# A change to a kernel

A Trainium2 kernel in Tile. Each change is traced through the code before it is run; then its result is given, and at the end why.

## The inputs

From the reference program:

~~~python
D_MODEL = 1024
BATCH = 1
SEQ = 256
DEPTH = 2
DEC_BATCH = 8
DEC_SEQ = 8
PAST_LEN = 2048
PAGE_SIZE = 128
MIX_W = D_MODEL
SSM_W = MIX_W // 2
SSM_P = 16
SSM_G = SSM_W // SSM_P
SSM_N = 64
ATTN_W = MIX_W - SSM_W
HEAD_DIM = 64
N_HEADS = ATTN_W // HEAD_DIM
N_KV = 2
GRP = N_HEADS // N_KV
KV_W = N_KV * HEAD_DIM
IN_W = SSM_W + ATTN_W + 2 * KV_W
WINDOW = 128
D_FF = 2816
PLE_DIM = 256
EPS = 1e-6
NEG_INF = -1e30
DT_MIN = 1e-3
DT_MAX = 1e-1
kernel_name = 'hymba_s5_swa_sink_macaron_step'
F32 = jnp.float32
_drawn_inputs = setup_inputs
def setup_inputs(seed: int = 0) -> dict:
    key = jax.random.key(seed)
    ks = iter(jax.random.split(key, 48))
    def nrm(shape, scale=1.0):
        return jax.random.normal(next(ks), shape, F32) * scale
    def gain(shape):
        return 1.0 + nrm(shape, 0.05)
    L = DEPTH
    inp = {}
    inp['x_prompt'] = nrm((BATCH, SEQ, D_MODEL))
    inp['x_sample'] = nrm((DEC_BATCH, DEC_SEQ, D_MODEL))
    inp['cache_k'] = nrm((L, DEC_BATCH, WINDOW, N_KV, HEAD_DIM))
    inp['cache_v'] = nrm((L, DEC_BATCH, WINDOW, N_KV, HEAD_DIM))
    inp['state_ssm_re'] = nrm((L, DEC_BATCH, SSM_G, SSM_N), 0.5)
    inp['state_ssm_im'] = nrm((L, DEC_BATCH, SSM_G, SSM_N), 0.5)
    inp['p_prompt'] = nrm((L, BATCH, SEQ, PLE_DIM))
    inp['p_sample'] = nrm((L, DEC_BATCH, DEC_SEQ, PLE_DIM))
    inp['ffn1_norm'] = gain((L, D_MODEL))
    inp['ffn1_w_gate'] = nrm((L, D_MODEL, D_FF), D_MODEL ** -0.5)
    inp['ffn1_w_up'] = nrm((L, D_MODEL, D_FF), D_MODEL ** -0.5)
    inp['ffn1_w_down'] = nrm((L, D_FF, D_MODEL), D_FF ** -0.5)
    inp['mix_norm'] = gain((L, D_MODEL))
    inp['w_in'] = nrm((L, D_MODEL, IN_W), D_MODEL ** -0.5)
    inp['ssm_lam_re'] = -0.5 + nrm((L, SSM_G, SSM_N), 0.01)
    inp['ssm_lam_im'] = jnp.pi * jnp.arange(SSM_N, dtype=F32) + nrm((L, SSM_G, SSM_N), 0.01)
    inp['ssm_log_dt'] = jax.random.uniform(next(ks), (L, SSM_G), F32, math.log(DT_MIN), math.log(DT_MAX))
    inp['ssm_b_re'] = nrm((L, SSM_G, SSM_N, SSM_P), (2 * SSM_P) ** -0.5)
    inp['ssm_b_im'] = nrm((L, SSM_G, SSM_N, SSM_P), (2 * SSM_P) ** -0.5)
    inp['ssm_c_re'] = nrm((L, SSM_G, SSM_P, SSM_N), (2 * SSM_N) ** -0.5)
    inp['ssm_c_im'] = nrm((L, SSM_G, SSM_P, SSM_N), (2 * SSM_N) ** -0.5)
    inp['ssm_d'] = nrm((L, SSM_W))
    inp['ssm_w_glu'] = nrm((L, SSM_W, SSM_W), SSM_W ** -0.5)
    inp['ssm_out_norm'] = gain((L, SSM_W))
    inp['attn_sinks'] = nrm((L, N_HEADS), 0.5)
    inp['attn_out_norm'] = gain((L, ATTN_W))
    inp['w_out'] = nrm((L, MIX_W, D_MODEL), MIX_W ** -0.5)
    inp['ffn2_norm'] = gain((L, D_MODEL))
    inp['ffn2_w_gate'] = nrm((L, D_MODEL, D_FF), D_MODEL ** -0.5)
    inp['ffn2_w_up'] = nrm((L, D_MODEL, D_FF), D_MODEL ** -0.5)
    inp['ffn2_w_down'] = nrm((L, D_FF, D_MODEL), D_FF ** -0.5)
    inp['ple_norm'] = gain((L, D_MODEL))
    inp['ple_w_gate'] = nrm((L, D_MODEL, D_MODEL), D_MODEL ** -0.5)
    inp['ple_w_proj'] = nrm((L, PLE_DIM, D_MODEL), PLE_DIM ** -0.5)
    inp['final_norm'] = gain((D_MODEL,))
    return inp
def setup_inputs(seed=0):
    import zlib
    import numpy as np
    out = dict(_drawn_inputs(seed))
    spreads = {}
    factors = {'ssm_lam_re': 17.569, 'attn_sinks': 3.283, 'ffn2_norm': 3.256, 'ple_norm': 32.742}
    for name, (base, spread) in spreads.items():
        noise = np.random.default_rng([zlib.crc32(name.encode()), seed]).standard_normal(out[name].shape)
        drawn = base * np.exp(spread * noise) if base else spread * noise
        out[name] = __import__('jax').numpy.asarray(drawn.astype(out[name].dtype))
    for name, factor in factors.items():
        out[name] = (out[name] * factor).astype(out[name].dtype)
    return out
~~~

## The kernel

This version passes the check below. Parts that the changes do not touch are left out, as marked.

~~~python
import math
from contextlib import ExitStack, nullcontext
import numpy as np
import concourse.bass as bass
import concourse.mybir as mybir
from concourse._compat import with_exitstack
from concourse.masks import make_identity
F32 = mybir.dt.float32
F32R = mybir.dt.float32r
AF = mybir.ActivationFunctionType
OP = mybir.AluOpType
AX = mybir.AxisListType
PSUM = bass.MemoryType.PSUM
DRAM = bass.MemoryType.DRAM
L = 2
P = 128
T = 320
TP = 256
D = 1024
KD = 8
FF = 22
HALVES = ((0, 12), (12, 22))
EPS = 1e-6
NC = 40
G = 32
NPRM = 44
SN = 107
STAT = (0, 107, 213)
PF = 2
WB = 4
MIXSEQ = 'w0 q0 p2 p3 u p8 e p9 v p4 i0 s0 p5 i1 r0 t0 s1 f0 x p6 i2 r1 w1 m0 f1 s2 p7 i3 r2 t1 m1 y0 f2 s3 z0 r3 y0 t2 m2 f3 z1 y0 w2 y1 m3 s4 z2 y1 f4 s5 y1 t3 w3 z3 m4 f5 y2 y2 z4 y2 y3 m5 y3 y3 a z5 z6 g0 g1 A0 n z7 A1 A2 S0 S1 S2 A3 S3'
ABUFS = {"s": 2, "p": 2, "qs": 1, "kc": 1, "vc": 1, "sx": 2, "pj": 1}
PBUFS = {"pa": 2, "pt": 3, "pc": 2, "po": 1}
KCUT = 7
NB = 32
NWARM = 14
LATER = 18
FAFTER = (5, 3, 4)
MAFTER = 2
PAFTER = 1
WTAG = ('pt', 'pt', 'pc', 'pc', 'po', 'pt', 'pc', 'pc')
@with_exitstack
def hybrid_step_kernel(ctx: ExitStack, tc, I, O):
    nc = tc.nc
    V, S, PE, PO = nc.vector, nc.scalar, nc.tensor, nc.gpsimd
    cpool = ctx.enter_context(tc.tile_pool(name="const", bufs=1))
    xpool = ctx.enter_context(tc.tile_pool(name="xres", bufs=1))
    wpool = ctx.enter_context(tc.tile_pool(name="wts", bufs=3))
    big = ctx.enter_context(tc.tile_pool(name="big", bufs=10))
    tab = ctx.enter_context(tc.tile_pool(name="tab", bufs=5))
    aux = ctx.enter_context(tc.tile_pool(name="aux", bufs=1))
    sm = ctx.enter_context(tc.tile_pool(name="small", bufs=1))
    pp_ = ctx.enter_context(tc.tile_pool(name="psum", bufs=1, space=PSUM))
    dram = ctx.enter_context(tc.tile_pool(name="scr", bufs=1, space=DRAM))
    uid = [0]
    def nm(s):
        uid[0] += 1
        return f"{s}_{uid[0]}"
    def bigt(shape, dt=F32):
        return big.tile(shape, dt, name=nm("big"), tag="big")
    def auxt(tag, shape):
        return aux.tile(shape, F32, name=nm(tag), tag=tag, bufs=ABUFS[tag])
    def pst(tag):
        return pp_.tile([P, 512], F32, name=nm(tag), tag=tag, bufs=PBUFS[tag])
    def pct():
        return pst("pc")[:, :T]
    def cp(out, in_):
        S.activation(out, in_, AF.Copy)
    xa = xpool.tile([P, 8, T], F32, name="xa")
    x = [xa[:, m, :] for m in range(8)]
    prm = cpool.tile([P, L * NPRM + 8], F32, name="prm")
    first = [wpool.tile([P, 1024], F32, name=nm("wr"), tag="wr", bufs=4) for _ in range(2)]
# ... lines 73 to 77 left out
        for raw, src in zip(first, firstw):
            headdma.append(nc.sync.dma_start(raw[:, 256 * q : 256 * q + 256],
                                             src[:, 256 * q : 256 * q + 256]).ins)
    zf = sm.tile([P, T], F32, name="zf", tag="ft", bufs=3)
    V.memset(zf, 0.0)
    zr_ = sm.tile([P, T], F32R, name="zr", tag="ft", bufs=3)
# ... lines 84 to 87 left out
    ident = cpool.tile([P, P], F32, name="ident")
    make_identity(nc, ident)
    ones = cpool.tile([P, 1], F32, name="ones")
    PO.memset(ones, 1.0)
    mhalf = cpool.tile([SN, 3], F32, name="mhalf")
    PO.memset(mhalf, -0.5)
    econ = cpool.tile([P, G], F32, name="econ")
    PO.memset(econ, math.e)
    maskp = cpool.tile([P, 384], F32, name="maskp")
    masks = cpool.tile([P, 384], F32, name="masks")
    sinkp = cpool.tile([P, L, 8], F32, name="sinkp")
    sinks = cpool.tile([P, L], F32, name="sinks")
    warm = cpool.tile([P, 1], F32, name="warm")
    S.activation(warm, ones, AF.Copy)
    GF1, GMIX, GF2, GPLE, GSSM, GATT, GDD = 0, 8, 16, 24, 32, 36, 40
    def gcol(l, off, m):
        c = l * NPRM + off + m
        return prm[:, c : c + 1]
# ... lines 106 to 135 left out
    lastdma = []
    def step(side):
        if side is not None:
            with tc.issue_after(lastwl[-1]), tc.issue_after(lastpool[-1]), tc.issue_after(lastdma[-1]):
                next(side, None)
    def wsplit(h, lo, raw, c):
        S.activation(h[:, c], raw[:, c], AF.Copy)
        lastwl.append(V.tensor_tensor(lo[:, c], raw[:, c], h[:, c].bitcast(F32),
                                      op=OP.subtract).ins)
    def wfetch():
        nxt = next(wsrc, None)
        if nxt is None:
            return
        src, n = nxt
        raw = wpool.tile([P, 1024], F32, name=nm("wr"), tag="wr", bufs=4)
        lastdma.append(nc.sync.dma_start(raw[:, :n], src).ins)
        h = wpool.tile([P, 1024], F32R, name=nm("wh"), tag="wh", bufs=WB)
        lo = wpool.tile([P, 1024], F32R, name=nm("wl"), tag="wl", bufs=WB)
        wsplit(h, lo, raw, slice(0, n))
        wready.append((h, lo))
    def wtake():
        while len(wready) < PF + 1:
            k = len(wready)
            wfetch()
            if len(wready) == k:
                break
        return wready.pop(0)
    waiting, held = [], []
    def mm3(ps, h, lo, off, pairs, start, stop):
        n = len(pairs)
        for k, (xh, xl) in enumerate(pairs):
            c = slice((off + k) * P, (off + k + 1) * P)
            with tc.issue_after(held[0]) if held else nullcontext():
                PE.matmul(ps, h[:, c], xh, start=start and k == 0, stop=False)
                PE.matmul(ps, h[:, c], xl, start=False, stop=False)
                mm = PE.matmul(ps, lo[:, c], xh, start=False, stop=stop and k == n - 1)
            if held:
                held[1] -= 3
# ... lines 174 to 180 left out
    class Norm:
        def __init__(self, nb, gain, split=True, pre=1.0):
            self.nb, self.gain, self.split, self.pre = nb, gain, split, pre
            self.acc = None
            self.sums = []
            self.h, self.l = [], []
        def add(self, m, src):
            if self.split:
                self.cut(m, src)
            self.stat(src, last=not self.split and m == self.nb - 1)
        def stat(self, src, mul=None, add=None, last=False):
            first = self.acc is None
            if first:
                self.acc = sm.tile([P, T], F32, name=nm("acc"), tag="acc", bufs=2)
            sq = self.acc if first else sm.tile([P, T], F32, name=nm("sq"), tag="sq", bufs=2)
            if mul is None:
                S.activation(sq, src, AF.Square, scale=self.pre)
            else:
                mul.tensor_tensor(sq, src, src, op=OP.mult)
            if last:
                self.sums.append(sq)
            elif not first:
                (add or V).tensor_tensor(self.acc, self.acc, sq, op=OP.add)
        def cut(self, m, src, scaled=None):
            if m % 4 == 0:
                self.h.append(bigt([P, 4, T], F32R))
                self.l.append(bigt([P, 4, T], F32R))
            h, lo = self.h[m // 4][:, m % 4, :], self.l[m // 4][:, m % 4, :]
            g = self.gain(m)
            if scaled is None:
                S.activation(h, src, AF.Copy, scale=g)
                V.scalar_tensor_tensor(lo, src, g, h.bitcast(F32), op0=OP.mult, op1=OP.subtract)
            else:
                V.scalar_tensor_tensor(src, src, g, scaled, op0=OP.mult, op1=OP.mult)
                S.activation(h, src, AF.Copy)
                V.tensor_tensor(lo, src, h.bitcast(F32), op=OP.subtract)
        def pairs(self):
            return [
                (self.h[m // 4][:, m % 4, :], self.l[m // 4][:, m % 4, :])
                for m in range(self.nb)
            ]
        def finish(self, then=None, hold=0):
            ps = pst("pa")
            for c, t0 in enumerate(STAT):
                sums = [self.acc] + self.sums
                for i, a in enumerate(sums):
                    mm = PE.matmul(ps[:SN, c : c + 1], a[:, t0 : t0 + SN], ones, start=i == 0,
                              stop=i == len(sums) - 1)
            ms = sm.tile([SN, 3], F32, name=nm("ms"), tag="ms", bufs=2)
            V.tensor_scalar(ms, ps[:SN, :3], 1.0 / (self.nb * P), EPS, op0=OP.mult, op1=OP.add)
            r4 = sm.tile([SN, 3], F32, name=nm("r4"), tag="r4", bufs=2)
            lastpool.append(PO.tensor_tensor(r4, ms, mhalf, op=OP.pow).ins)
            if then is None:
                return self.spread(r4)
            def later():
                pr = self.spread(r4)
                r = sm.tile([P, T], F32, name=nm("r"), tag="r", bufs=2)
                if self.pre == 1.0:
                    V.tensor_copy(r, pr)
                else:
                    V.tensor_scalar(r, pr, self.pre, None, op0=OP.mult)
                then(r)
            waiting.append([hold or LATER, later])
            if hold:
                held[:] = [mm.ins, hold]
        def spread(self, r4):
            pr = pst("pa")
            for c, t0 in enumerate(STAT):
                PE.transpose(pr[:, t0 : t0 + SN], r4[:, c : c + 1].to_broadcast([SN, P]),
                             ident[:SN, :SN])
            return pr[:, :T]
    def ffn(l, idx, pre, post, side=None, after=3, head=False):
# ... lines 253 to 255 left out
        def got(v):
            nonlocal r
            r = v
        if after < 5:
            S.activation(warm, pre.acc[:, 0:1], AF.Silu)
        for hi_, (m0, m1) in enumerate(HALVES):
            at = []
            def act(m, pg, pu):
                t = sm.tile([P, T], F32, name=nm("ft"), tag="ft", bufs=3)
                V.tensor_tensor(t, pg, r, op=OP.mult)
                S.activation(t, t, AF.Silu)
                a = sm.tile([P, T], F32, name=nm("fa"), tag="fa", bufs=2)
                V.tensor_tensor(a, pu, t, op=OP.mult)
                if (m - m0) % 2 == 0:
                    at.append(bigt([P, 2, 2, T], F32R))
                h, lo = at[-1][:, m % 2, 0, :], at[-1][:, m % 2, 1, :]
                S.activation(h, a, AF.Copy)
                V.tensor_tensor(lo, a, h.bitcast(F32), op=OP.subtract)
                step(side)
# ... lines 275 to 307 left out
            for mo in range(8):
# ... lines 309 to 313 left out
                t = sm.tile([P, T], F32, name=nm("fd"), tag="ft", bufs=3)
# ... lines 315 to 319 left out
    wb_d = [dram.tile([4, P, 1024], F32, name=f"wbd{l}") for l in range(L)]
    wc_d = [dram.tile([4, P, 1024], F32, name=f"wcd{l}") for l in range(L)]
    kt_d = [dram.tile([512, 240], F32, name=f"ktd{l}") for l in range(L)]
    tt_d = [dram.tile([P, 4096], F32, name=f"ttd{l}") for l in range(L)]
    gtab = []
    TWO_PI = 2.0 * math.pi
# ... lines 326 to 328 left out
    MAGIC = 12582912.0
    def st(name, shape=(P, G), bufs=1):
        return sm.tile(list(shape), F32, name=nm(name), tag=name, bufs=bufs)
    def cmul(orr, oi, ar, ai, br, bi, shape):
        t1 = st("cm1", (P, 4, G))
        t2 = st("cm2", (P, 4, G))
        n = shape[1]
        V.tensor_tensor(t1[:, :n], ar, br, op=OP.mult)
        V.tensor_tensor(t2[:, :n], ai, bi, op=OP.mult)
        V.tensor_tensor(orr, t1[:, :n], t2[:, :n], op=OP.subtract)
        t3 = st("cm3", (P, 4, G))
        t4 = st("cm4", (P, 4, G))
        V.tensor_tensor(t3[:, :n], ar, bi, op=OP.mult)
        V.tensor_tensor(t4[:, :n], ai, br, op=OP.mult)
        V.tensor_tensor(oi, t3[:, :n], t4[:, :n], op=OP.add)
    def powers(pr, pi):
        PO.memset(pr[:, 0, :], 1.0)
        PO.memset(pi[:, 0, :], 0.0)
        for m in (1, 2, 4):
            shp = [P, m, G]
            cmul(pr[:, m + 1 : 2 * m + 1, :], pi[:, m + 1 : 2 * m + 1, :],
                 pr[:, m : m + 1, :].to_broadcast(shp), pi[:, m : m + 1, :].to_broadcast(shp),
                 pr[:, 1 : m + 1, :], pi[:, 1 : m + 1, :], shp)
    def prep(l):
        yield
        lam = st("lam", (P, 3, G))
        nc.sync.dma_start(lam, I["lam"][l])
        lr, li, ld = lam[:, 0], lam[:, 1], lam[:, 2]
        bt = auxt("kc", [P, 2, G, 16])
        nc.sync.dma_start(bt, I["bt"][l])
        ct = auxt("vc", [P, 2, G, 16])
        nc.sync.dma_start(ct, I["ct"][l])
        pr, pi = st("pwr", (P, 9, G)), st("pwi", (P, 9, G))
        dt = st("dt")
        PO.tensor_tensor(dt, econ, ld, op=OP.pow)
        zr, zi = st("zr"), st("zi")
        PO.tensor_tensor(zr, lr, dt, op=OP.mult)
        PO.tensor_tensor(zi, li, dt, op=OP.mult)
        er = st("er")
        PO.tensor_tensor(er, econ, zr, op=OP.pow)
        yield
        if l == 0:
            zt = auxt("sx", [P, 4, 112])
# ... lines 372 to 385 left out
        V.tensor_scalar(zi, zi, 0.5, None, op0=OP.mult)
        h2 = st("h2")
        V.tensor_tensor(h2, zi, zi, op=OP.mult)
# ... lines 389 to 393 left out
        V.scalar_tensor_tensor(sn, sn, 1.0, zi, op0=OP.add, op1=OP.mult)
# ... lines 395 to 397 left out
        V.tensor_scalar(cs, cs, 1.0, None, op0=OP.add)
        t = st("pt")
        V.tensor_tensor(t, sn, sn, op=OP.mult)
# ... lines 401 to 404 left out
        V.scalar_tensor_tensor(us, sn, 2.0, cs, op0=OP.mult, op1=OP.mult)
# ... lines 406 to 425 left out
        V.tensor_tensor(t, uc, uc, op=OP.mult)
        V.tensor_tensor(er, us, us, op=OP.mult)
        V.tensor_tensor(t, t, er, op=OP.add)
# ... lines 429 to 450 left out
        am = st("am")
        V.tensor_scalar(am, pr[:, 1, :], -1.0, None, op0=OP.add)
        den, d2 = st("den"), st("d2")
        V.tensor_tensor(den, lr, lr, op=OP.mult)
        V.tensor_tensor(d2, li, li, op=OP.mult)
        V.tensor_tensor(den, den, d2, op=OP.add)
        V.reciprocal(den, den)
        qr, qi, q2 = st("qr"), st("qi"), st("q2")
        V.tensor_tensor(qr, am, lr, op=OP.mult)
        V.tensor_tensor(q2, pi[:, 1, :], li, op=OP.mult)
        V.tensor_tensor(qr, qr, q2, op=OP.add)
        V.tensor_tensor(qr, qr, den, op=OP.mult)
        V.tensor_tensor(qi, pi[:, 1, :], lr, op=OP.mult)
        V.tensor_tensor(q2, am, li, op=OP.mult)
        V.tensor_tensor(qi, qi, q2, op=OP.subtract)
        V.tensor_tensor(qi, qi, den, op=OP.mult)
        shb = [P, G, 16]
        bb = auxt("sx", [P, 2, G, 16])
        tb = auxt("s", [P, G, 16])
        qrb, qib = qr.unsqueeze(2).to_broadcast(shb), qi.unsqueeze(2).to_broadcast(shb)
        V.tensor_tensor(bb[:, 0], bt[:, 0], qrb, op=OP.mult)
        V.tensor_tensor(tb, bt[:, 1], qib, op=OP.mult)
        V.tensor_tensor(bb[:, 0], bb[:, 0], tb, op=OP.subtract)
        V.tensor_tensor(bb[:, 1], bt[:, 1], qrb, op=OP.mult)
        V.tensor_tensor(tb, bt[:, 0], qib, op=OP.mult)
        V.tensor_tensor(bb[:, 1], bb[:, 1], tb, op=OP.add)
        qb = auxt("sx", [P, 1088])
        bst = qb[:, 0:512].rearrange("p (g c) -> p g c", c=16)
        V.tensor_copy(bst[0:64], bb[0:64, 0])
        V.tensor_copy(bst[64:128], bb[64:128, 1])
        yield
        q = qb[:, 512:1088].rearrange("p (t k g) -> p t k g", t=2, k=9)
        prr, pir = st("prr", (P, 8, G)), st("pir", (P, 8, G))
        for k in range(8):
            cp(prr[:, 7 - k], pr[:, k])
            cp(pir[:, 7 - k], pi[:, k])
        V.tensor_copy(q[0:64, 0, 0:8], prr[0:64])
        V.tensor_copy(q[64:128, 0, 0:8], pir[64:128])
        V.tensor_scalar(q[0:64, 1, 0:8], pir[0:64], -1.0, None, op0=OP.mult)
        V.tensor_copy(q[64:128, 1, 0:8], prr[64:128])
        yield
        for gb in range(4):
            es = []
            for hf in range(2):
                gs = slice(gb * 8 + hf * 4, gb * 8 + hf * 4 + 4)
                e = auxt("s", [P, 4, 8, 16])
                e2 = auxt("p", [P, 4, 8, 16])
                sh = [P, 4, 8, 16]
                for i, o in ((0, e), (1, e2)):
                    V.tensor_tensor(
                        o,
                        q[:, i, 0:8, gs].rearrange("p k g -> p g k").unsqueeze(3).to_broadcast(sh),
                        bb[:, i, gs, :].unsqueeze(2).to_broadcast(sh), op=OP.mult)
                V.tensor_tensor(e, e, e2, op=OP.add)
                es.append(e)
            yield
            for hf in range(2):
                wst = auxt("p", [P, 4, P])
                pw = pst("pa")
                for g in range(4):
                    PE.transpose(pw[:, g * P : (g + 1) * P],
                                 es[hf][:, g].rearrange("p k q -> p (k q)"), ident)
                cp(wst, pw.rearrange("p (g c) -> p g c", g=4))
                nc.sync.dma_start(wb_d[l][gb][:, hf * 512 : hf * 512 + 512],
                                  wst.rearrange("p g c -> p (g c)"))
            yield
        qc = q
        V.tensor_copy(qc[0:64, 0], pr[0:64])
        V.tensor_scalar(qc[64:128, 0], pi[64:128], -1.0, None, op0=OP.mult)
        V.tensor_scalar(qc[0:64, 1], pi[0:64], -1.0, None, op0=OP.mult)
        V.tensor_scalar(qc[64:128, 1], pr[64:128], -1.0, None, op0=OP.mult)
        ktd = kt_d[l][:, 112:].rearrange("(p b q j) c -> j b p q c", b=2, q=4, j=4)
        pk = None
        for gb in range(4):
            cas = []
            for hf in range(2):
                gs = slice(gb * 8 + hf * 4, gb * 8 + hf * 4 + 4)
                ca = auxt("s", [P, 4, 9, 16])
                c2 = auxt("p", [P, 4, 9, 16])
                sh = [P, 4, 9, 16]
                for i, o in ((0, ca), (1, c2)):
                    V.tensor_tensor(
# ... lines 533 to 551 left out
            if gb % 2 == 1:
                if gb == 1:
                    kt2 = auxt("kc", [P, 2, 512])
                kt = kt2[:, gb // 2]
                cp(kt, pk)
                for j in range(4):
                    p0 = j * 32 + (j % 2) * 16
                    nc.sync.dma_start(ktd[j, gb // 2],
                                      kt[p0 : p0 + 16].rearrange("p (q c) -> p q c", c=P))
            yield
        src = kt_d[l].rearrange("(p g) c -> p g c", g=G)
        for i in range(8):
            dst = tt_d[l][i * 16 : i * 16 + 16, :].rearrange("p (g c) -> p g c", c=P)
            PO.dma_start(dst, src[:, :, (7 - i) * 16 : (7 - i) * 16 + P])
            if i % 4 == 3:
                yield
    def mix(l, pre, post):
        xs = pre.pairs()
        rr = []
        pend = []
        groups = [0]
        tabs = {}
        ud = dram.tile([4 * P, 8, NC], F32, name=f"ud{l}")
        def load(kind, gb):
            t = tabs[kind, gb] = tab.tile([P, 8, P], F32, name=nm(kind), tag="tab")
            src = {"wb": wb_d[l][gb], "wc": wc_d[l][gb], "tt": tt_d[l][:, gb * 1024 : (gb + 1) * 1024]}
            nc.sync.dma_start(t.rearrange("p g c -> p (g c)"), src[kind])
        for gb in range(4):
            load("wb", gb)
        u2 = bigt([P, 4, 8, NC])
        U = bigt([P, G, NC])
        Vt = bigt([P, G, NC])
        qT = bigt([P, 4, T])
        kv = []
        def proj(m):
            h, lo = wtake()
            ps = pct() if m in (0, 1, 4, 5, 6, 7) else pst("pt")[:, :T]
            mm3(ps, h, lo, 0, xs, True, True)
            pend.append((m, ps))
            groups[0] += 1
            if groups[0] == MAFTER:
                pre.finish(rr.append)
            drain()
        def proj2(m):
            w = [wtake(), wtake()]
            ps = [pct(), pct()]
            for k0, k1 in ((0, KCUT), (KCUT, 8)):
                for p, (wh, wl) in zip(ps, w):
                    mm3(p, wh, wl, k0, xs[k0:k1], k0 == 0, k1 == 8)
            pend.extend(((m, ps[0]), (m + 1, ps[1])))
            groups[0] += 2
            if groups[0] == MAFTER:
                pre.finish(rr.append)
            drain()
        def drain(need=None):
            if need is not None and not rr and any(m == need for m, _ in pend):
                waiting.pop(0)[1]()
            while rr and pend:
                evac(*pend.pop(0))
        def evac(m, ps):
            r = rr[0]
            if m < 4:
                V.tensor_tensor(u2[:, m].rearrange("p j c -> p c j"),
                                ps.rearrange("p (c j) -> p c j", j=8),
                                r.rearrange("p (c j) -> p c j", j=8), op=OP.mult)
            elif m < 8:
                V.tensor_tensor(qT[:, m - 4, :], ps, r, op=OP.mult)
            else:
                t = sm.tile([P, T], F32, name=nm("kv"), tag=f"kv{m}", bufs=1)
                V.tensor_tensor(t, ps, r, op=OP.mult)
                PO.dma_start(O["kvT"][l, m - 8], t)
                kv.append(t)
        behind = []
        def shuffle(k):
            for gb in range(4):
                drain(gb)
                nc.sync.dma_start(ud[gb * P : gb * P + P], u2[:, gb])
            src = ud.rearrange("(g p) j c -> j p g c", p=16)
            for j in range(8):
                nc.sync.dma_start(U[j * 16 : j * 16 + 16], src[j])
        def chunk_in(gb):
            pv = pst("pa")
            for g in range(8):
                for e in range(0, P, 64):
                    mm = PE.matmul(pv[e : e + 64, g * NC : (g + 1) * NC],
                                   tabs["wb", gb][:, g, e : e + 64], U[:, gb * 8 + g, :],
                                   start=True, stop=True)
            behind[:] = [mm.ins]
            cp(Vt[:, gb * 8 : gb * 8 + 8, :], pv[:, : 8 * NC].rearrange("p (g c) -> p g c", g=8))
        gr, gi, ect, est, dec = gtab[l]
        H = bigt([P, G, NC])
        fin = st("fin", (P, G, 9))
        h0 = st("h0", (P, G, 8))
        nc.sync.dma_start(h0, I["h0"][l])
        PO.memset(H[:, :, 0:1], 0.0)
        S.activation(H[:, :, NB:NC], h0, AF.Copy)
        def rotate(gb):
            gs = slice(gb * 8, gb * 8 + 8)
            v = Vt[:, gs, 0:NB]
            c, z = ect[:, gs], est[:, gs]
            tg = auxt("s", [P, 3, 8, NB])
            t, w, g = tg[:, 0], tg[:, 1], tg[:, 2]
            def turn(src):
                V.tensor_tensor(t, src, c, op=OP.mult)
                V.tensor_tensor(w[0:64], src[64:128], z[64:128], op=OP.mult)
                V.tensor_tensor(w[64:128], src[0:64], z[0:64], op=OP.mult)
            turn(v)
            V.tensor_tensor(t, t, w, op=OP.subtract)
            V.tensor_tensor_scan(g.rearrange("p g c -> p (g c)"),
                                 dec[:, gs].rearrange("p g c -> p (g c)"),
                                 t.rearrange("p g c -> p (g c)"), 0.0, OP.mult, OP.add)
            turn(g)
            V.tensor_tensor(H[:, gs, 1:NB], t[:, :, 0 : NB - 1], w[:, :, 0 : NB - 1], op=OP.add)
            V.tensor_tensor(fin[:, gs, 8:9], t[:, :, NB - 1 : NB], w[:, :, NB - 1 : NB], op=OP.add)
        kct = auxt("kc", [P, 8, P])
        nc.sync.dma_start(kct, I["kc"][l])
        vct = auxt("vc", [P, 8, P])
        nc.sync.dma_start(vct, I["vc"][l])
        ya = bigt([P, 4, T])
        vtok = sm.tile([P, 3, P], F32, name=nm("vtok"), tag="vtok", bufs=1)
        qs = auxt("qs", [P, 8, 2, 32])
        hold = {}
        def attn_setup():
            kT, vT = kv
            hold["kT"] = kT
            pv = pst("pt")
            for c, t0 in enumerate((0, P, T - P)):
                PE.transpose(pv[:, c * P : (c + 1) * P], vT[:, t0 : t0 + P], ident)
            cp(vtok, pv[:, : 3 * P].rearrange("p (c d) -> p c d", c=3))
            PO.memset(qs, 0.0)
        def sample_q():
            for kvh in range(2):
                pz = slice(kvh * 64, kvh * 64 + 64)
                cp(qs[pz, :, kvh, :].rearrange("p b (m i) -> p m b i", m=4),
                   qT[pz, :, TP:T].rearrange("p m (b i) -> p m b i", i=8))
        class Prompt:
            def __init__(self, m):
                self.m = m
            def scores(self):
                m, kT = self.m, hold["kT"]
                s = self.s = auxt("s", [P, 2, 386])
                PO.tensor_copy(s[:, :, 0:386:385],
                               sinkp[:, l, 2 * m : 2 * m + 2].unsqueeze(2).to_broadcast([P, 2, 2]))
                for k in range(2):
                    pz = slice(k * 64, k * 64 + 64)
                    ps = pst("pt")
                    PE.matmul(ps[:, 0:256], qT[pz, m, P : 2 * P], kT[pz, 0:256],
                              start=True, stop=True)
                    PE.matmul(ps[:, 256:384], qT[pz, m, 0:P], kT[pz, 0:P], start=True, stop=True)
                    V.scalar_tensor_tensor(s[:, k, 1:385], ps[:, 0:384], 0.125, maskp,
                                           op0=OP.mult, op1=OP.add)
                mneg = sm.tile([P, 2, 2], F32, name=nm("mneg"), tag="mneg", bufs=2)
                dn = sm.tile([P, 2, 2, 2], F32, name=nm("dn"), tag="dn", bufs=2)
# ... lines 705 to 713 left out
            def flip(self):
                pt = self.pt = auxt("p", [P, 6, P])
                for n in (1, 0):
                    pp = pst("pt")
                    for kb in range(n + 1):
                        for k in range(2):
                            c = kb * 2 + k
                            r0 = (1 if n else 257) + kb * P
                            PE.transpose(pp[:, c * P : (c + 1) * P], self.s[:, k, r0 : r0 + P], ident)
                    w = 2 * (n + 1)
                    cp(pt[:, 2 * n : 2 * n + w], pp[:, : w * P].rearrange("p (c q) -> p c q", c=w))
            def mix(self):
                po = pst("po")
                for n in (1, 0):
                    for kb in range(n + 1):
                        for k in range(2):
                            PE.matmul(po[k * 64 : k * 64 + 64, n * P : (n + 1) * P],
                                      vtok[:, kb, k * 64 : k * 64 + 64],
                                      self.pt[:, 2 * n + kb * 2 + k, :], start=kb == 0, stop=kb == n)
                cp(ya[:, self.m, 0:TP], po[:, 0:TP])
        class Sample:
            def __init__(self, tp):
                self.tp = tp
            def scores(self):
                tp = self.tp
                if tp == 0:
                    sample_q()
                ps = pst("pt")[:, :384].rearrange("p (t c) -> p t c", t=2)
                for t in range(2):
                    for bl in range(2):
                        b = 4 * tp + 2 * t + bl
                        PE.matmul(ps[bl * 64 : bl * 64 + 64, t, 0:P],
                                  qs[:, b].rearrange("p k c -> p (k c)"), kct[:, b, :],
                                  start=True, stop=True)
                for t in range(2):
                    b = 4 * tp + 2 * t
                    PE.matmul(ps[:, t, P:192], qs[:, b : b + 2].rearrange("p b k c -> p (b k c)"),
                              hold["kT"][:, TP:T], start=True, stop=True)
                s = self.s = sm.tile([P, 2, 193], F32, name=nm("ss"), tag="ss", bufs=2)
# ... lines 753 to 761 left out
                mneg = sm.tile([P, 2], F32, name=nm("sneg"), tag="sneg", bufs=2)
                V.tensor_reduce(mneg, s, axis=AX.X, op=OP.max, negate=True)
                dn = sm.tile([P, 2, 2], F32, name=nm("sdn"), tag="sdn", bufs=2)
# ... lines 765 to 770 left out
            def flip(self):
                pp = pst("pt")
                for t in range(2):
                    PE.transpose(pp[:, t * P : (t + 1) * P], self.s[:, t, 0:P], ident)
                for t in range(2):
                    PE.transpose(pp[:, (2 + t) * P : (3 + t) * P], self.s[:, t, 64:192], ident)
                pt = self.pt = auxt("p", [P, 4, P])
                cp(pt, pp.rearrange("p (t c) -> p t c", t=4))
            def mix(self):
                tp = self.tp
                if tp == 0:
                    hold["pos"] = pst("po")
                pos = hold["pos"][:, :256].rearrange("p (b c) -> p b c", b=8)
                pt = self.pt.rearrange("p (h b) (l k c) -> p h k (b l) c", h=2, l=2, k=2)
                for k in range(2):
                    PE.matmul(pos[k * 64 : k * 64 + 64, 4 * tp : 4 * tp + 4, :],
                              vtok[64:, 2, k * 64 : k * 64 + 64], pt[64:, 1, k],
                              start=True, stop=False)
                for b in range(4):
                    for k in range(2):
                        PE.matmul(pos[k * 64 : k * 64 + 64, 4 * tp + b, :],
                                  vct[:, 4 * tp + b, k * 64 : k * 64 + 64], pt[:, 0, k, b],
                                  start=False, stop=b == 3)
                if tp == 1:
                    cp(ya[:, :, TP:T].rearrange("p m (b i) -> p b m i", i=8),
                       pos.rearrange("p b (m i) -> p b m i", m=4))
        yg = bigt([P, 4, T])
        ygh, ygl = bigt([P, 4, T], F32R), bigt([P, 4, T], F32R)
        def chunk_out(gb):
            tt_, wc_ = tabs["tt", gb], tabs["wc", gb]
            yx = auxt("sx", [NC, 8, 8, 16])
            py = pst("pa")
            for g2 in range(4):
                for src, w, first in ((U, tt_, True), (H, wc_, False)):
                    for e in range(2):
                        g8 = g2 * 2 + e
                        PE.matmul(py[e * 64 : e * 64 + NC, g2 * P : (g2 + 1) * P],
                                  src[:, gb * 8 + g8, :], w[:, g8, :],
                                  start=first, stop=not first)
                if g2 == 1:
                    yield
            for e in range(2):
                cp(yx[:, :, e::2, :].rearrange("c j g p -> c g j p"),
                   py[e * 64 : e * 64 + NC].rearrange("c (g j p) -> c g j p", g=4, j=8))
            yield
            po = pst("pa")
            for j in range(8):
                PE.transpose(po[:, j * NC : (j + 1) * NC],
                             yx[:, j].rearrange("c g p -> c (g p)"), ident[:NC, :NC])
            V.scalar_tensor_tensor(yg[:, gb, :].rearrange("p (c j) -> p j c", j=8),
                                   u2[:, gb], gcol(l, GDD, gb),
                                   po[:, :T].rearrange("p (j c) -> p j c", j=8),
                                   op0=OP.mult, op1=OP.add)
            t = sm.tile([P, T], F32, name=nm("ge"), tag="ft", bufs=3)
            S.activation(t, yg[:, gb, :], AF.Square, scale=math.sqrt(0.044715))
            V.scalar_tensor_tensor(t, t, 1.0, yg[:, gb, :], op0=OP.add, op1=OP.mult)
            S.activation(t, t, AF.Tanh, scale=math.sqrt(2.0 / math.pi))
            V.scalar_tensor_tensor(yg[:, gb, :], t, 1.0, yg[:, gb, :], op0=OP.add, op1=OP.mult)
            S.activation(ygh[:, gb, :], yg[:, gb, :], AF.Copy)
            V.tensor_tensor(ygl[:, gb, :], yg[:, gb, :], ygh[:, gb, :].bitcast(F32),
                            op=OP.subtract)
            yield
        ns = Norm(4, lambda m: gcol(l, GSSM, m), pre=0.25)
        na = Norm(4, lambda m: gcol(l, GATT, m))
        ygp = [(ygh[:, k, :], ygl[:, k, :]) for k in range(4)]
        def glu(mp):
            h, lo = wtake()
            for mm in range(2):
                m = mp * 2 + mm
                ps = pct()
                mm3(ps, h, lo, mm * 4, ygp, True, True)
                t = sm.tile([P, T], F32, name=nm("gs"), tag="ft", bufs=3)
                S.activation(t, ps, AF.Tanh, scale=0.25)
                V.scalar_tensor_tensor(yg[:, m, :], t, 1.0, yg[:, m, :], op0=OP.add, op1=OP.mult)
                ns.stat(yg[:, m, :])
        acc = {}
        def wout(n, mp):
            h, lo = wtake()
            for mm in range(2):
                mo = mp * 2 + mm
                nrm = ns if n == "wos" else na
                first = mo not in acc
                if first:
                    acc[mo] = pst(WTAG[mo])[:, :T]
                mm3(acc[mo], h, lo, mm * 4, nrm.pairs(), first, not first)
                if not first:
                    V.tensor_tensor(x[mo], x[mo], acc[mo], op=OP.add)
                    post(mo)
        def attn_norm():
            for m in range(4):
                na.stat(ya[:, m, :])
            na.finish(lambda ra: [na.cut(m, ya[:, m, :], ra) for m in range(4)], 12)
        def ssm_norm():
            ns.finish(lambda rs: [ns.cut(m, yg[:, m, :], rs) for m in range(4)], 12)
        un = [Prompt(m) for m in range(4)] + [Sample(0), Sample(1)]
        co = [chunk_out(gb) for gb in range(4)]
        ops = {
            "p": proj, "q": proj2, "i": chunk_in, "u": shuffle, "r": rotate,
            "v": lambda k: attn_setup(), "s": lambda k: un[k].scores(),
            "f": lambda k: un[k].flip(), "m": lambda k: un[k].mix(),
            "y": lambda k: next(co[k], None), "g": glu,
            "a": lambda k: attn_norm(), "n": lambda k: ssm_norm(),
            "x": lambda k: ple_load(l), "z": ple_proj,
            "t": lambda k: load("tt", k), "w": lambda k: load("wc", k),
            "e": lambda k: S.activation(warm, rr[0][:, 0:1], AF.Exp),
            "A": lambda k: wout("woa", k), "S": lambda k: wout("wos", k),
        }
        for o in seq:
            with tc.issue_after(behind[0]) if behind and o[0] in "pzg" else nullcontext():
                ops[o[0]](int(o[1:] or 0))
        shp = [P, G, 8]
        ft = auxt("s", [P, 2, G, 8])
        V.tensor_tensor(ft[:, 0], h0, gr.unsqueeze(2).to_broadcast(shp), op=OP.mult)
        for a, b in ((0, 64), (64, 0)):
            V.tensor_tensor(ft[a : a + 64, 1], h0[b : b + 64],
                            gi[b : b + 64].unsqueeze(2).to_broadcast([64, G, 8]), op=OP.mult)
        V.tensor_tensor(ft[:, 0], ft[:, 0], Vt[:, :, NB:NC], op=OP.add)
        V.tensor_tensor(fin[:, :, 0:8], ft[:, 0], ft[:, 1], op=OP.add)
        PO.dma_start(O["hf"][l], fin)
        PO.dma_start(O["kcs"][l], kct[:, :, 8:P])
        PO.dma_start(O["vcs"][l], vct[8:P])
    pj_now = {}
    def ple_load(l):
        pj = pj_now["pj"] = auxt("pj", [P, 8, T])
        praw = pj[:, 6:8]
        nc.sync.dma_start(praw, I["pT"][l])
        pp = bigt([P, 2, 2, T], F32R)
        for k in range(2):
            S.activation(pp[:, k, 0, :], praw[:, k, :], AF.Copy)
            V.tensor_tensor(pp[:, k, 1, :], praw[:, k, :], pp[:, k, 0, :].bitcast(F32),
                            op=OP.subtract)
        pj_now["pairs"] = [(pp[:, k, 0, :], pp[:, k, 1, :]) for k in range(2)]
    def ple_proj(m):
        if m % 4 == 0:
            pj_now["w"] = wtake()
        ps = pct()
        mm3(ps, *pj_now["w"], (m % 4) * 2, pj_now["pairs"], True, True)
        cp(pj_now["pj"][:, m, :], ps)
    def ple(l, pre, post):
        xs = pre.pairs()
        r = None
        def got(v):
            nonlocal r
            r = v
# ... lines 915 to 917 left out
        def gate(m, pg):
            t = sm.tile([P, T], F32, name=nm("pg"), tag="ft", bufs=3)
            V.tensor_tensor(t, pg, r, op=OP.mult)
            S.activation(t, t, AF.Sigmoid)
            V.tensor_tensor(t, pj[:, m, :], t, op=OP.mult)
            V.tensor_tensor(x[m], x[m], t, op=OP.add)
            post(m)
# ... lines 925 to 934 left out
    for raw in first:
        next(wsrc)
        wready.append((wpool.tile([P, 1024], F32R, name=nm("wh"), tag="wh", bufs=WB),
                       wpool.tile([P, 1024], F32R, name=nm("wl"), tag="wl", bufs=WB)))
# ... lines 939 to 967 left out
        S.activation(x[m], x[m], AF.Copy, scale=gf)
    r = pre.finish()
    for i, (m0, m1) in enumerate(((0, 1), (1, 3), (3, 6), (6, 8))):
# ... lines 971 to 973 left out
def _blocks(w, mper, kper=None):
    n, k, m = w.shape
    a = w.reshape(n, k // P, P, m // (P * mper), mper, P)
    a = a.transpose(0, 3, 2, 4, 1, 5)
    return a.reshape(n, m // (P * mper), P, mper * (k // P) * P)
def _cols(v):
    n, f = v.shape
    return v.reshape(n, f // P, P).transpose(2, 0, 1)
def _layout(inp):
    np_ = {k: np.asarray(v) for k, v in inp.items()}
    A = {}
# ... lines 985 to 1038 left out
_OUTS = {
# ... lines 1040 to 1045 left out
def _build(arrays):
    import concourse.bacc as _bacc
    import concourse.tile as _tile
    nc = _bacc.Bacc("TRN2", target_bir_lowering=False, num_devices=1,
                     dynamic_dma_scratch_size=4096)
    I = {
        n: nc.dram_tensor(n, a.shape, mybir.dt.from_np(a.dtype), kind="ExternalInput").ap()
        for n, a in arrays.items()
    }
    O = {n: nc.dram_tensor("o_" + n, s, F32, kind="ExternalOutput").ap() for n, s in _OUTS.items()}
    with _tile.TileContext(nc) as tc:
        hybrid_step_kernel(tc, I, O)
    return nc
# ... lines 1059 to 1069 left out
    hf = R["hf"].reshape(L, 2, 64, G, 9)
# ... lines 1071 to 1074 left out
def kernel(**inputs):
    from concourse.bass_utils import run_bass_kernel_spmd as _run
    arrays = _layout(inputs)
    nc = _build(arrays)
    r = _run(nc, [arrays], core_ids=[0])
    return _unlayout({n: np.asarray(r.results[0]["o_" + n]) for n in _OUTS})
~~~

## The check

Each version is built for the chip and then run in the instruction-level simulator with its race detector on. The run must end, and the outputs must be finite and agree with the reference within bounds. A version can fail by a data race, a semaphore race, a deadlock, NaN or inf, wrong values, a read of memory that it has not written, or a refusal by the build. The simulator fills memory that was never written with NaN and refuses most reads of bytes that still belong to an earlier tile. Tile gives a tile its slot at its first write; tiles of one tag take their slots in the order in which the code first writes them, while other ready work may be reordered; a deadlock over slots is found when the kernel is built.

## Change 1, to the kernel above

~~~diff
--- before.py
+++ after.py
@@ -28,7 +28,7 @@
 STAT = (0, 107, 213)
 PF = 2
 WB = 4
-MIXSEQ = 'w0 q0 p2 p3 u p8 e p9 v p4 i0 s0 p5 i1 r0 t0 s1 f0 x p6 i2 r1 w1 m0 f1 s2 p7 i3 r2 t1 m1 y0 f2 s3 z0 r3 y0 t2 m2 f3 z1 y0 w2 y1 m3 s4 z2 y1 f4 s5 y1 t3 w3 z3 m4 f5 y2 y2 z4 y2 y3 m5 y3 y3 a z5 z6 g0 g1 A0 n z7 A1 A2 S0 S1 S2 A3 S3'
+MIXSEQ = 'w0 q0 p2 p3 u p8 e p9 v p4 s0 p5 s1 f0 p6 i0 t0 r0 i1 w1 r1 f1 i2 t1 r2 i3 w2 r3 x p7 m0 y0 s2 y0 m1 s3 f2 t2 y1 w3 m2 f3 y1 m3 s4 z0 t3 y2 z1 f4 y2 z2 s5 z3 y3 f5 y2 y1 y0 m4 z4 y3 y3 z5 z6 m5 a g0 g1 A0 n z7 A1 A2 S0 S1 S2 A3 S3'
 ABUFS = {"s": 2, "p": 2, "qs": 1, "kc": 1, "vc": 1, "sx": 2, "pj": 1}
 PBUFS = {"pa": 2, "pt": 3, "pc": 2, "po": 1}
 KCUT = 7
@@ -153,6 +153,9 @@
         lo = wpool.tile([P, 1024], F32R, name=nm("wl"), tag="wl", bufs=WB)
         wsplit(h, lo, raw, slice(0, n))
         wready.append((h, lo))
+    def later_load(out, src):
+        with tc.issue_after(lastdma[-1]):
+            nc.sync.dma_start(out, src)
     def wtake():
         while len(wready) < PF + 1:
             k = len(wready)
@@ -351,6 +354,8 @@
                  pr[:, 1 : m + 1, :], pi[:, 1 : m + 1, :], shp)
     def prep(l):
         yield
+        if l == 0:
+            yield
         lam = st("lam", (P, 3, G))
         nc.sync.dma_start(lam, I["lam"][l])
         lr, li, ld = lam[:, 0], lam[:, 1], lam[:, 2]
@@ -465,6 +470,7 @@
         V.tensor_tensor(qi, qi, q2, op=OP.subtract)
         V.tensor_tensor(qi, qi, den, op=OP.mult)
         shb = [P, G, 16]
+        yield
         bb = auxt("sx", [P, 2, G, 16])
         tb = auxt("s", [P, G, 16])
         qrb, qib = qr.unsqueeze(2).to_broadcast(shb), qi.unsqueeze(2).to_broadcast(shb)
@@ -480,40 +486,6 @@
         V.tensor_copy(bst[64:128], bb[64:128, 1])
         yield
         q = qb[:, 512:1088].rearrange("p (t k g) -> p t k g", t=2, k=9)
-        prr, pir = st("prr", (P, 8, G)), st("pir", (P, 8, G))
-        for k in range(8):
-            cp(prr[:, 7 - k], pr[:, k])
-            cp(pir[:, 7 - k], pi[:, k])
-        V.tensor_copy(q[0:64, 0, 0:8], prr[0:64])
-        V.tensor_copy(q[64:128, 0, 0:8], pir[64:128])
-        V.tensor_scalar(q[0:64, 1, 0:8], pir[0:64], -1.0, None, op0=OP.mult)
-        V.tensor_copy(q[64:128, 1, 0:8], prr[64:128])
-        yield
-        for gb in range(4):
-            es = []
-            for hf in range(2):
-                gs = slice(gb * 8 + hf * 4, gb * 8 + hf * 4 + 4)
-                e = auxt("s", [P, 4, 8, 16])
-                e2 = auxt("p", [P, 4, 8, 16])
-                sh = [P, 4, 8, 16]
-                for i, o in ((0, e), (1, e2)):
-                    V.tensor_tensor(
-                        o,
-                        q[:, i, 0:8, gs].rearrange("p k g -> p g k").unsqueeze(3).to_broadcast(sh),
-                        bb[:, i, gs, :].unsqueeze(2).to_broadcast(sh), op=OP.mult)
-                V.tensor_tensor(e, e, e2, op=OP.add)
-                es.append(e)
-            yield
-            for hf in range(2):
-                wst = auxt("p", [P, 4, P])
-                pw = pst("pa")
-                for g in range(4):
-                    PE.transpose(pw[:, g * P : (g + 1) * P],
-                                 es[hf][:, g].rearrange("p k q -> p (k q)"), ident)
-                cp(wst, pw.rearrange("p (g c) -> p g c", g=4))
-                nc.sync.dma_start(wb_d[l][gb][:, hf * 512 : hf * 512 + 512],
-                                  wst.rearrange("p g c -> p (g c)"))
-            yield
         qc = q
         V.tensor_copy(qc[0:64, 0], pr[0:64])
         V.tensor_scalar(qc[64:128, 0], pi[64:128], -1.0, None, op0=OP.mult)
@@ -565,6 +537,40 @@
             PO.dma_start(dst, src[:, :, (7 - i) * 16 : (7 - i) * 16 + P])
             if i % 4 == 3:
                 yield
+        prr, pir = st("prr", (P, 8, G)), st("pir", (P, 8, G))
+        for k in range(8):
+            cp(prr[:, 7 - k], pr[:, k])
+            cp(pir[:, 7 - k], pi[:, k])
+        V.tensor_copy(q[0:64, 0, 0:8], prr[0:64])
+        V.tensor_copy(q[64:128, 0, 0:8], pir[64:128])
+        V.tensor_scalar(q[0:64, 1, 0:8], pir[0:64], -1.0, None, op0=OP.mult)
+        V.tensor_copy(q[64:128, 1, 0:8], prr[64:128])
+        yield
+        for gb in range(4):
+            es = []
+            for hf in range(2):
+                gs = slice(gb * 8 + hf * 4, gb * 8 + hf * 4 + 4)
+                e = auxt("s", [P, 4, 8, 16])
+                e2 = auxt("p", [P, 4, 8, 16])
+                sh = [P, 4, 8, 16]
+                for i, o in ((0, e), (1, e2)):
+                    V.tensor_tensor(
+                        o,
+                        q[:, i, 0:8, gs].rearrange("p k g -> p g k").unsqueeze(3).to_broadcast(sh),
+                        bb[:, i, gs, :].unsqueeze(2).to_broadcast(sh), op=OP.mult)
+                V.tensor_tensor(e, e, e2, op=OP.add)
+                es.append(e)
+            yield
+            for hf in range(2):
+                wst = auxt("p", [P, 4, P])
+                pw = pst("pa")
+                for g in range(4):
+                    PE.transpose(pw[:, g * P : (g + 1) * P],
+                                 es[hf][:, g].rearrange("p k q -> p (k q)"), ident)
+                cp(wst, pw.rearrange("p (g c) -> p g c", g=4))
+                nc.sync.dma_start(wb_d[l][gb][:, hf * 512 : hf * 512 + 512],
+                                  wst.rearrange("p g c -> p (g c)"))
+            yield
     def mix(l, pre, post):
         xs = pre.pairs()
         rr = []
@@ -625,10 +631,9 @@
         def shuffle(k):
             for gb in range(4):
                 drain(gb)
-                nc.sync.dma_start(ud[gb * P : gb * P + P], u2[:, gb])
+                PO.dma_start(ud[gb * P : gb * P + P], u2[:, gb])
             src = ud.rearrange("(g p) j c -> j p g c", p=16)
-            for j in range(8):
-                nc.sync.dma_start(U[j * 16 : j * 16 + 16], src[j])
+            PO.dma_start(U.rearrange("(j p) g c -> j p g c", p=16), src)
         def chunk_in(gb):
             pv = pst("pa")
             for g in range(8):
@@ -642,7 +647,7 @@
         H = bigt([P, G, NC])
         fin = st("fin", (P, G, 9))
         h0 = st("h0", (P, G, 8))
-        nc.sync.dma_start(h0, I["h0"][l])
+        later_load(h0, I["h0"][l])
         PO.memset(H[:, :, 0:1], 0.0)
         S.activation(H[:, :, NB:NC], h0, AF.Copy)
         def rotate(gb):
@@ -670,6 +675,7 @@
         ya = bigt([P, 4, T])
         vtok = sm.tile([P, 3, P], F32, name=nm("vtok"), tag="vtok", bufs=1)
         qs = auxt("qs", [P, 8, 2, 32])
+        na = Norm(4, lambda m: gcol(l, GATT, m))
         hold = {}
         def attn_setup():
             kT, vT = kv
@@ -684,6 +690,22 @@
                 pz = slice(kvh * 64, kvh * 64 + 64)
                 cp(qs[pz, :, kvh, :].rearrange("p b (m i) -> p m b i", m=4),
                    qT[pz, :, TP:T].rearrange("p m (b i) -> p m b i", i=8))
+        def attn_stat(m):
+            if na.acc is None:
+                na.acc = sm.tile([P, T], F32, name=nm("acc"), tag="acc", bufs=2)
+                hold["acc"] = True
+            else:
+                hold["acc"] = False
+            if m is not None:
+                sq = na.acc if hold["acc"] else sm.tile([P, T], F32, name=nm("sq"), tag="sq", bufs=2)
+                S.activation(sq[:, 0:TP], ya[:, m, 0:TP], AF.Square)
+                if not hold["acc"]:
+                    V.tensor_tensor(na.acc[:, 0:TP], na.acc[:, 0:TP], sq[:, 0:TP], op=OP.add)
+                return
+            sq = sm.tile([P, 4, 64], F32, name=nm("sq"), tag="sq", bufs=2)
+            S.activation(sq, ya[:, :, TP:T], AF.Square)
+            V.tensor_tensor(sq[:, 0:2], sq[:, 0:2], sq[:, 2:4], op=OP.add)
+            V.tensor_tensor(na.acc[:, TP:T], sq[:, 0], sq[:, 1], op=OP.add)
         class Prompt:
             def __init__(self, m):
                 self.m = m
@@ -731,6 +753,7 @@
                                       vtok[:, kb, k * 64 : k * 64 + 64],
                                       self.pt[:, 2 * n + kb * 2 + k, :], start=kb == 0, stop=kb == n)
                 cp(ya[:, self.m, 0:TP], po[:, 0:TP])
+                attn_stat(self.m)
         class Sample:
             def __init__(self, tp):
                 self.tp = tp
@@ -794,6 +817,7 @@
                 if tp == 1:
                     cp(ya[:, :, TP:T].rearrange("p m (b i) -> p b m i", i=8),
                        pos.rearrange("p b (m i) -> p b m i", m=4))
+                    attn_stat(None)
         yg = bigt([P, 4, T])
         ygh, ygl = bigt([P, 4, T], F32R), bigt([P, 4, T], F32R)
         def chunk_out(gb):
@@ -831,7 +855,6 @@
                             op=OP.subtract)
             yield
         ns = Norm(4, lambda m: gcol(l, GSSM, m), pre=0.25)
-        na = Norm(4, lambda m: gcol(l, GATT, m))
         ygp = [(ygh[:, k, :], ygl[:, k, :]) for k in range(4)]
         def glu(mp):
             h, lo = wtake()
@@ -857,11 +880,9 @@
                     V.tensor_tensor(x[mo], x[mo], acc[mo], op=OP.add)
                     post(mo)
         def attn_norm():
-            for m in range(4):
-                na.stat(ya[:, m, :])
-            na.finish(lambda ra: [na.cut(m, ya[:, m, :], ra) for m in range(4)], 12)
+            na.finish(lambda ra: [na.cut(m, ya[:, m, :], ra) for m in range(4)])
         def ssm_norm():
-            ns.finish(lambda rs: [ns.cut(m, yg[:, m, :], rs) for m in range(4)], 12)
+            ns.finish(lambda rs: [ns.cut(m, yg[:, m, :], rs) for m in range(4)])
         un = [Prompt(m) for m in range(4)] + [Sample(0), Sample(1)]
         co = [chunk_out(gb) for gb in range(4)]
         ops = {
@@ -893,7 +914,7 @@
     def ple_load(l):
         pj = pj_now["pj"] = auxt("pj", [P, 8, T])
         praw = pj[:, 6:8]
-        nc.sync.dma_start(praw, I["pT"][l])
+        later_load(praw, I["pT"][l])
         pp = bigt([P, 2, 2, T], F32R)
         for k in range(2):
             S.activation(pp[:, k, 0, :], praw[:, k, :], AF.Copy)
~~~

### Trace

1. Hunks in order.
 - `MIXSEQ`: new order of the mix operations; touches tags `pa`, `pt`, `pc`, `po`, `s`, `p`, `sx`, `tab`.
 - `later_load`: a sync DMA with an issue edge after `lastdma[-1]`.
 - `prep`: one extra yield for layer 0, one before `bb`.
 - `prep`: the block writing `wb_d` moves behind the `kt_d`/`tt_d` block.
 - `shuffle`: DMAs go to PO, and eight loads of `U` become one with a split partition dimension.
 - `h0` and `praw` use `later_load`.
 - `na` is created earlier; `attn_stat` accumulates 0:256 per prompt unit and 256:320 once.
 - Both norm finishes drop `hold` 12, so `LATER` = 18.

2. MIXSEQ, inputs before use. `v` follows p8 and p9, so `kv` has two entries. s0 follows q0 and `v`. i0 follows `u`. s4 calls `sample_q`, which reads all four `qT` blocks; p4 to p7 all precede s4. z0 to z7 follow `x`. All hold.

3. Tag `tab`, 5 slots. wb0 to wb3 and wc0 fill five. t0 follows i0, w1 follows i1, t1 follows i2, w2 follows i3: each gets a freed wb slot. t2 needs a sixth; it stands after the second y0, which issues the last reads of tt0 and wc0. w3 takes the other of that pair. t3 stands after the second y1, where tt1 and wc1 end. No blockage.

4. Tag `s`, 2 slots. s0 and s1 fill both; f0 ends s0, and r0's `tg` takes it. r1's `tg` comes after r0 ends. f1 ends s1, so r2 and r3 have room. s2, s3, f2, f3, then `yg`-side work uses none. Tag `p`: pt0 and pt1 end at m0 and m1 before f2; pt2 and pt3 end before f4; f4 and f5 precede m4 with both slots free. Both close.

5. `chunk_out` by hand. The yields are in `if g2 == 1`, after the two `cp(yx...)`, and at the end. So call 1 writes `py` for g2 = 0, 1; call 2 writes g2 = 2, 3, then copies into `yx` (tag `sx`); call 3 transposes `yx` into `po` (tag `pa`). The old sequence finished each block's third call before the next block's second, so at most one `yx` was live.

6. The new order of y operations is: y0, y0, y1, y1, y2, y2, y3, y2, y1, y0, y3, y3. Each block still has three calls, so no output is skipped. The question is how many `yx` tiles are live. `ABUFS` gives `"sx": 2`.
 - second y0: yx0 first written, slot A.
 - second y1: yx1 first written, slot B. yx0 is unread so far.
 - second y2: yx2 first written, needing a third slot. The read of yx0 is in the third y0, and that of yx1 in the third y1, both later in the code.

7. Could the scheduler pull the third y0 ahead? Other ready work may be reordered, but that call writes a `pst("pa")` tile, and tiles of one tag take their slots in code order. The `pa` order from here is py2 (first y2), py3 (first y3), po2 (third y2), po1, po0. Hence po0 cannot be first written before po1, nor po1 before po2. The transposes writing po2 read yx2. yx2 awaits the release of yx0 or yx1; those await the transposes into po0 or po1; those await po2, which awaits yx2. The cycle is closed.

8. The two `pa` slots tighten it. py2 is released only after both copies into yx2, which are stuck. py3 takes the other slot, and its release needs yx3, later in `sx` order than yx2. So po2 has no `pa` slot either. Does an older `sx` tile matter? In mix only `yx` is printed with that tag, and earlier prep tiles could only take slots away. No printed line frees yx0 or yx1 otherwise.

9. `prep` move. bb must survive the `qc` block; it holds one `sx` slot and `qb` the other. The `qc` lines printed read `bst` (in qb), and `pr`, `pi` are unchanged in them; `kt2` takes tag `kc`, whose `bt` was last read while forming `bb`. The later block rewrites q[..., 0:8] in full before reading. Lines 533-551 are left out, so an `sx` use there is not judged. Extra yields: the draining of `side` is also not judged. `wb_d` is a tracked DRAM tile.

10. `shuffle`. All of `U` is named once: 8 × 16 partitions × 32 × 40. But `U.rearrange("(j p) g c -> j p g c", p=16)` has dim 1 stepping whole partitions on the SBUF side. The source steps (j: 40, p: 320) do not merge into one dimension, and j stays leading. The Trainium skill, "DMA: Bandwidth & Descriptors", states that such a pattern builds and runs but mis-addresses, taking partitions from dim 0 only. On silicon, most rows of U would then be wrong. Whether the simulator models it is not shown; this is a second suspicion.

11. `attn_stat`. m0 makes `na.acc` and squares into 0:256; m1, m2, m3 add. m5 calls it with None: `sq` [128, 4, 64] is 256 elements under a 320-element tag; pairs 0:2 + 2:4, then 0 + 1 into 256:320. `STAT` windows end at 213 + 107 = 320, all written before `a`. Tag `acc`: pre's tile ends at its finish, na then ns hold the two slots, and post's first write at S0 follows na's finish. Sound.

12. Later loads and `hold`. `h0` and `praw` keep their tracked readers; the added edge only points back to an earlier sync DMA. Without hold, 18 counts down over g0 and g1 (48 matmuls) before A0, and over z7 and A1 (6 + 24) before S0, if the counter runs per matmul; its lines are left out.

13. Ranking. The cycle of steps 6 to 8 exists on every schedule and is found at build time. The DMA pattern of step 10 could matter as well. The forecast is a deadlock over `sx` slots, with `pa` order preventing any escape.

Verdict before the run: it deadlocks (chance of passing: 4 in 100).

### Result

The version deadlocked.

~~~text
DeadlockException: Deadlock detected!
Tile sx_649_3771 (needed by I-3804, InstActivation from kernel.py::68) is waiting for a slot of tag 'sx' of pool 'aux' (bufs=2); all of that tag's slots are held by sx_612_3594, sx_630_3680.
Tile wh_697_4064 (needed by I-4066, InstActivation from kernel.py::142) is waiting for a slot of tag 'wh' of pool 'wts' (bufs=4); all of that tag's slots are held by wh_607_3554, wh_645_3757, wh_672_3921, wh_684_4001.
Tile wr_728_4238 (needed by I-4239, InstDMACopy from kernel.py::151) is waiting for a slot of tag 'wr' of pool 'wts' (bufs=4); all of that tag's slots are held by wr_696_4062, wr_705_4106, wr_714_4154, wr_723_4206.
If the tiles on a line above must be live at the same time, raise bufs= for their tag or give some of them another tag.
  line 1099, in kernel: nc = _build(arrays)
  line 1077, in _build: with _tile.TileContext(nc) as tc:
~~~

## Trying a fix

Steps 6 and 7 found it: sx_649_3771 is yx2, whose copy I-3804 lacks a slot; sx_612_3594 and sx_630_3680 are yx0 and yx1. The wh and wr lines likely follow. Third y0 and y1 must precede second y2. Step 10's partition-splitting DMA is mended too, still on PO.

~~~diff
--- before.py
+++ after.py
@@ -29,5 +29,5 @@
 PF = 2
 WB = 4
-MIXSEQ = 'w0 q0 p2 p3 u p8 e p9 v p4 s0 p5 s1 f0 p6 i0 t0 r0 i1 w1 r1 f1 i2 t1 r2 i3 w2 r3 x p7 m0 y0 s2 y0 m1 s3 f2 t2 y1 w3 m2 f3 y1 m3 s4 z0 t3 y2 z1 f4 y2 z2 s5 z3 y3 f5 y2 y1 y0 m4 z4 y3 y3 z5 z6 m5 a g0 g1 A0 n z7 A1 A2 S0 S1 S2 A3 S3'
+MIXSEQ = 'w0 q0 p2 p3 u p8 e p9 v p4 s0 p5 s1 f0 p6 i0 t0 r0 i1 w1 r1 f1 i2 t1 r2 i3 w2 r3 x p7 m0 y0 s2 y0 m1 s3 f2 t2 y1 w3 m2 f3 y1 m3 s4 z0 t3 y0 z1 f4 y1 z2 s5 z3 y2 f5 y2 y2 y3 m4 z4 y3 y3 z5 z6 m5 a g0 g1 A0 n z7 A1 A2 S0 S1 S2 A3 S3'
 ABUFS = {"s": 2, "p": 2, "qs": 1, "kc": 1, "vc": 1, "sx": 2, "pj": 1}
 PBUFS = {"pa": 2, "pt": 3, "pc": 2, "po": 1}
@@ -634,5 +634,6 @@
                 PO.dma_start(ud[gb * P : gb * P + P], u2[:, gb])
             src = ud.rearrange("(g p) j c -> j p g c", p=16)
-            PO.dma_start(U.rearrange("(j p) g c -> j p g c", p=16), src)
+            for j in range(8):
+                PO.dma_start(U[j * 16 : j * 16 + 16], src[j])
         def chunk_in(gb):
             pv = pst("pa")
~~~

The y order becomes 0 0 1 1 0 1 2 2 2 3 3 3: two yx tiles are live at most, and each is read before the next needs its slot. In pa, po0 and po1 now precede py2. The first four y calls stay, so t2, w3 and t3 still find tab slots. Eight U loads cover all 128 partitions once. The risk left is what the deadlock hid: the omitted draining of prep with its extra yields, and the unheld norms. Chance of passing: 82 in 100.

The patched version passed the check.

The check passes: the deadlock is gone, and the fault is cured. "Third y0 and y1 must precede second y2" asks too much: one freed slot serves yx2, so third y0 alone would do there. The patched order therefore moves more than the deadlock required. The single `U` load becomes eight, a hunk that no run tested alone; the patched version was not run on a chip.

## Why change 1 failed

Tiles of one tag are first written in code order, a rule stated with the check; the counts of `sx` and `pa` are in the code. It decides the case because the reads that would free `yx` fill `pa` tiles behind the blocked one. Before the change, `MIXSEQ` finished all three calls of each block before the next block's second, so one `yx` was live and the same `chunk_out` lines were safe.

On a chip. The build stops while the instructions are being ordered, so no program exists and nothing reaches a chip.

The trace in hindsight. Steps 6 and 7 decided it, with `pa` order closing the way out. The message confirms the `sx` shortage; the `pa` part rests on the code.

Step 9 is false in "The `qc` lines printed read `bst`": the printed `qc` lines write the `q` part of `qb` and never touch `bst`, which the printed code only writes, just before them; any read would be in the left-out lines. Step 2 names the wrong input for s0: `q0` fills `u2`, while s0 reads `qT` block 0, which p4 fills; p4 also precedes s0, so its conclusion stands. The remarks on `side` and on `sx` in lines 533-551, and the counter in step 12, rested on left-out lines. The patched version keeps those parts of the change and passes, so none of them fails there; the lines themselves remain unseen.

The second suspicion, step 10's single load of `U` with a split partition dimension, was not run. The patched version no longer has that load. Whether the simulator models it stays open.

To carry over. When a sequence string interleaves generator stages, write out for each tag which tiles are written and not yet past their last use at every step, and compare with `bufs`. Then check whether the freeing read itself fills a tile of another tag whose code order puts it behind the blocked work.
